# A change to a kernel

A Trainium2 kernel in raw Bass. Each change is traced through the code before it is run; then its result is given, and at the end why.

## The inputs

From the reference program:

~~~python
D_MODEL = 1024
BATCH = 1
SEQ = 256
DEPTH = 1
N_META = 16
CHUNK = 128
PAD = CHUNK - N_META
CONF_WIDTH = D_MODEL
CONF_KERNEL = 31
SSM_INNER = 2 * D_MODEL
SSM_HEAD_DIM = 64
SSM_HEADS = SSM_INNER // SSM_HEAD_DIM
SSM_GROUPS = 4
SSM_STATE = 128
SSM_CONV = 7
XBC_WIDTH = SSM_INNER + 2 * SSM_GROUPS * SSM_STATE
N_BRANCHES = 2
N_EXPERTS = 16
CAPACITY_FACTOR = 2
EXPERT_FF = 2 * D_MODEL
OFF_CONF = 0
OFF_Z = OFF_CONF + 2 * CONF_WIDTH
OFF_XBC = OFF_Z + SSM_INNER
OFF_DT = OFF_XBC + XBC_WIDTH
OFF_GATE = OFF_DT + 2 * SSM_HEADS
IN_WIDTH = OFF_GATE + N_BRANCHES * D_MODEL
EPS = 1e-6
GLA_HEADS = 4
GLA_DK = 64
GLA_DV = 128
GLA_GATE_RANK = 16
GLA_GATE_TEMP = 16.0
GLA_CHUNK = 64
SWA_HEADS = 8
SWA_KV_HEADS = 2
SWA_HEAD_DIM = 64
SWA_WINDOW = 128
SWA_BLOCK = 128
PEER_HEADS = 8
PEER_N_KEYS = 128
PEER_N_EXPERTS = PEER_N_KEYS * PEER_N_KEYS
PEER_QUERY_DIM = 256
PEER_TOPK = 16
PEER_TOKEN_BLOCK = 128
RMS_EPS = 1e-6
GLA_QK_WIDTH = GLA_HEADS * GLA_DK
def setup_inputs(seed=0):
    out = dict(first_inputs(seed))
    for name, value in second_inputs(seed + 1).items():
        if name != "x":
            out[name + "_2"] = value
    return out
def setup_inputs(seed=0):
    import zlib
    import numpy as np
    out = dict(_drawn_inputs(seed))
    spreads = {}
    factors = {'b_conf_dw': 3.736,
     'conf_ln_g': 6.147,
     'conf_ln_b': 6.094,
     'b_ssm_conv': 3.054,
     'ssm_d': 6.537,
     'w_ssm_norm': 4.605,
     'w_norm_ffn': 3.852,
     'norm1_g_2': 7.273,
     'norm2_g_2': 64.0,
     'b_gla_alpha_2': 8.0,
     'gla_norm_g_2': 24.645,
     'swa_sinks_2': 40.28,
     'swa_norm_g_2': 64.0,
     'final_g_2': 8.111}
    for name, (base, spread) in spreads.items():
        noise = np.random.default_rng([zlib.crc32(name.encode()), seed]).standard_normal(out[name].shape)
        drawn = base * np.exp(spread * noise) if base else spread * noise
        out[name] = __import__('jax').numpy.asarray(drawn.astype(out[name].dtype))
    for name, factor in factors.items():
        out[name] = (out[name] * factor).astype(out[name].dtype)
    return out
~~~

## The kernel

This version passes the check below. Parts that the changes do not touch are left out, as marked.

~~~python
from contextlib import ExitStack
import concourse.bass as bass
from concourse import mybir
P = 128
F32 = mybir.dt.float32
F32R = mybir.dt.float32r
U32 = mybir.dt.uint32
ACT = mybir.ActivationFunctionType
ALU = mybir.AluOpType
AX_X = mybir.AxisListType.X
D = 1024
KT = D // P
SEQ = 256
META = 16
T = META + SEQ
TT = ((0, 128), (128, 128), (256, T - 256))
EPS = 1e-6
CONF_TAPS = 31
CONF_PAD = CONF_TAPS // 2
# ... lines 20 to 24 left out
GROUPS = 4
# ... lines 26 to 32 left out
EXPERTS = 16
CAP = 2 * T // EXPERTS
FF = 2 * D
FT = FF // P
FIRST = 1
RING = 4
SLOT = 4096
# ... lines 40 to 50 left out
        self.sem, self.n = sem, 0
# ... lines 52 to 55 left out
    def link(self, eng, ins):
        self.step(ins)
        eng.wait_ge(self.sem, self.n)
# ... lines 59 to 64 left out
        self.freed = {}
# ... lines 66 to 75 left out
    def load(self, sp, i):
        if i >= RING:
            sp.wait_ge(*self.freed[i - RING])
        self.fetch(sp, i)
# ... lines 80 to 94 left out
    neg, exp, w_out, log_out = (s.sem(f"{name}_{k}") for k in ("neg", "exp", "w", "log"))
# ... lines 96 to 120 left out
SCANS = (FWD, BWD)
SCAN_COLS = [sum(n for _, n, _ in scan) for scan in SCANS]
DECAYS = 3
SCAN_ALL = sum(SCAN_COLS)
# ... lines 125 to 127 left out
ADA_AT = 288
# ... lines 129 to 164 left out
def mixer(nc, s):
    w, ps = s.t1, s.ps
    tiles, ada = plan_mixer(s)
    pos = {(kind, m): t for t, (kind, m, _, _) in enumerate(tiles)}
# ... lines 169 to 191 left out
        w.freed[unit] = (ada_done, k + 1)
# ... lines 193 to 213 left out
    with nc.Block() as block:
        @block.gpsimd
        def _(pool):
# ... lines 217 to 225 left out
            pool.affine_select(out=s.since[:, :, :], in_=s.since[:, :, :], compare_op=ALU.is_ge, fill=0.0,
                               base=0, pattern=[[P, len(TT)], [-1, T]], channel_multiplier=1).then_inc(masks, 1)
# ... lines 228 to 235 left out
        def _(sp):
# ... lines 237 to 240 left out
            before = {tiles[pos["ssm", m]][2]: m + 1 for m in range(1, 3)}
            for i in range(len(w.units)):
                w.load(sp, i)
                if i == ada[-1] + RING:
                    sp.wait_ge(ada_out, 1 + HALVES - 8)
                    for q in range(4):
                        sp.dma_start(s.mod48[q // 2:48:2, 64 * (q % 2):64 * (q % 2) + 64], s.modrow[32 * q:32 * q + 1, :, :])\
# ... lines 248 to 268 stand in the diff
            def convolve(padded, out, ms, taps, bias, n_taps, done):
                for j in range(n_taps):
                    for m in ms:
                        tap = taps[:, m * n_taps + j:m * n_taps + j + 1]
                        src = padded[:, m, j:j + T]
                        if j == 0:
                            ins = dve.tensor_scalar(out[:, m, :], src, tap, bias[:, m:m + 1], ALU.mult, ALU.add)
                        else:
                            dve.wait_ge(s.dve.sem, s.dve.n - (len(ms) - 1))
# ... lines 278 to 283 left out
                    if j == n_taps - 2:
                        dve.wait_ge(s.dve.sem, s.dve.n)
# ... lines 286 to 290 left out
            def conv_conf():
                for half in range(2):
# ... lines 293 to 296 left out
                    part = s.cpad[:, 4 * half:4 * half + 4, CONF_PAD:CONF_PAD + T]
# ... lines 298 to 459 left out
            for m in range(KT):
# ... lines 461 to 467 left out
                dve.tensor_tensor(s.u[:, m, :], s.u[:, m, :], s.gates[:, KT + m, :], ALU.add).then_inc(evac_d, 1)
# ... lines 469 to 482 left out
            link(dve.tensor_tensor(s.mod[:, :], ps[:, 3, 0:48], s.col("ada_b"), ALU.add))
            for m in range(KT):
                t = pos["out", m]
                dve.wait_ge(tiled, t + 1)
                dve.tensor_tensor(s.h[:, m, :], s.h[:, m, :], ps[:, t % 2, 0:T], ALU.add).then_inc(evac_d, 1)
                if m + 2 < KT:
                    lower_weights(parts_of[pos["out", m + 2]][0])
# ... lines 490 to 496 stand in the diff
                if t >= 2:
                    pe.wait_ge(*evac[t - 2])
                bank = ps[:, t % 2, :]
                if kind == "dt":
                    for j, (t0, n) in enumerate(TT):
                        for k in range(KT):
                            last = pe.matmul(bank[0:n, j * 64:j * 64 + 64], s.u[:, k, t0:t0 + n], wt[:, k, :],
                                             start=k == 0, stop=k == KT - 1)
                elif kind in ("sum", "var"):
                    pe.wait_ge(*((conf_done, KT) if kind == "sum" else (centred2, 1)))
                    src = s.conf if kind == "sum" else lngrid
                    for k in range(KT):
                        last = pe.matmul(bank[:, 0:T], s.ones[:, :], src[:, k, :], start=k == 0, stop=k == KT - 1)
                elif t not in parts_of:
                    for k in range(KT):
                        last = pe.matmul(bank[:, 0:T], wt[:, k, c:c + P], s.u[:, k, :], start=k == 0, stop=k == KT - 1)
                else:
                    hi, hi_sem, lo, lo_sem = {"conf": (s.conf_hi, c_hi, s.conf_lo, c_lo), "ssm": (s.y_hi, y_hi, s.y_lo, y_lo),
                                              "out": (s.m_hi, m_hi, s.u_lo, m_lo)}.get(kind, (s.u_hi_mid, u_hi, s.u_lo_mid, u_lo))
                    if t == mid[0]:
                        pe.wait_ge(u_lo, 1)
                    for n in parts_of[t]:
                        k0 = parts[n][1]
                        pe.wait_ge(w_hi, n + 1)
                        for src, sem in ((hi, hi_sem), (lo, lo_sem)):
                            for k in range(KT):
                                if m == 0 and t not in mid:
                                    pe.wait_ge(sem, k0 + k + 1)
# ... lines 525 to 530 stand in the diff
                                             start=False, stop=n == parts_of[t][-1] and k == KT - 1)
                last.then_inc(tiled, 1)
            def ada_products(k):
                wt = w.wait(pe, ada[k])
                at = 64 * k if k < 8 else ADA_AT
# ... lines 536 to 538 left out
                if k >= 8:
                    pe.wait_ge(y_out, k - 7)
# ... lines 541 to 554 left out
            def turn_sums():
                pe.wait_ge(sums, 1)
                for j, (t0, n) in enumerate(TT):
                    last = pe.matmul(ps[0:n, 3, 64 * j:64 * j + 64], s.csT[:, t0:t0 + n], s.ident[0:64, 0:64],
                                     is_transpose=True, start=True, stop=True)
# ... lines 560 to 567 left out
            def turn_x(i):
                j, q = i // 4, i % 4
                t0, n = TT[j]
# ... lines 571 to 574 left out
                for r in range(4):
                    last = pe.matmul(ps[0:n, 5 + i % 3, P * r:P * r + P], s.xbc[:, 4 * q + r, t0:t0 + n], s.ident[:, :],
                                     is_transpose=True, start=True, stop=True)
                last.then_inc(xt, 1)
            def rows(h):
# ... lines 580 to 585 left out
            def scan_pair(p):
# ... lines 587 to 589 left out
                for d in range(2):
                    for j, (t0, n) in enumerate(TT):
                        c0, width, at = SCANS[d][j]
# ... lines 593 to 598 left out
            def sum_squares(ms):
                for m in ms:
                    pe.wait_ge(squared, m + 1)
                    pe.matmul(ps[:, 7, 0:T], s.ones[:, :], s.sq[:, m % 4, :], start=m == 0, stop=m == IT - 1,
                              skip_group_check=True).then_inc(y_sum, 1)
# ... lines 604 to 655 left out
            for m in range(KT):
                proj(pos["ssm", m])
                if m == 3:
                    pe.wait_ge(ada_sent, 16 * 4)
# ... lines 660 to 680 stand in the diff
            def round_weights(n):
                act.wait_ge(*w.ready[parts[n][0]])
# ... lines 683 to 685 left out
                act.activation(upper_part(n), weights_of(n), ACT.Copy).then_inc(w_hi, 1)
# ... lines 687 to 718 left out
            def decays(h):
# ... lines 720 to 722 left out
                for d in range(2):
                    for j, (t0, n) in enumerate(TT):
                        c0, width, at = SCANS[d][j]
# ... lines 726 to 822 left out
            act.activation(s.std[:, :], ps[:, 7, 0:T], ACT.Sqrt, bias=s.eps[:, 0:1], scale=1.0 / INNER).then_inc(ystd, 1)
# ... lines 824 to 827 left out
            for m in range(KT):
                for n in parts_of[pos["ssm", m]]:
                    round_weights(n + 2)
                act.wait_ge(evac_d, KT + m + 1)
                act.activation(s.m_hi[:, m, :], s.u[:, m, :], ACT.Copy).then_inc(m_hi, 1)
            for m in range(KT):
                if m + 2 < KT:
                    round_weights(parts_of[pos["out", m + 2]][0])
                act.wait_ge(evac_d, 2 * KT + m + 1)
                act.activation(s.conf[:, m, :], s.h[:, m, :], ACT.Square).then_inc(hsq, 1)
SLOTS = EXPERTS * CAP
HALF = 64
PAIR = HALF + CAP
# ... lines 841 to 855 stand in the diff
    def source(e, u):
        if u < 8:
            rows = (s.d["w_gate"], s.d["w_up"])[u % 2][e, 256 * (u // 2):256 * (u // 2) + 256, :]
# ... lines 859 to 891 stand in the diff
            sp.wait_ge(products, 8 * e + u + 1 + FIRST)
        else:
            sp.wait_ge(down, 4 * e + u - 8 + 1 + FIRST)
# ... lines 895 to 936 stand in the diff
                                last = pe.matmul(s.ps[HALF * j:HALF * j + CAP, 2 * c + u % 2, :],
                                                 s.tokens[:, 2 * (u // 2) + k, :],
# ... lines 939 to 944 stand in the diff
                        last = pe.matmul(s.ps[:, 4, PAIR * q:PAIR * q + PAIR],
                                         s.hidden[:, c, :].rearrange("t (p q) -> t q p", q=4)[:, q, :],
                                         s.ident[0:PAIR, 0:PAIR], is_transpose=True, start=True, stop=True)
                    last.then_inc(turned, 1)
                    pe.wait_ge(turned_out, 2 * e + c + 1)
                    for j in range(2):
                        wd = arrived(pe, e, 8 + 2 * c + j)
                        for q in range(4):
                            for half in range(2):
                                last = pe.matmul(s.ps[HALF * half:HALF * half + CAP, 5, :],
                                                 s.hidden_t[:, c, q, HALF * j:HALF * j + CAP],
                                                 wd[q // 2][:, 1024 * (q % 2) + 512 * half:1024 * (q % 2) + 512 * half + 512],
# ... lines 957 to 1058 stand in the diff
            link(dve.tensor_tensor(exp[:, :, :], ps[:, 7, EXPERTS:4 * EXPERTS].rearrange("p (j e) -> p j e", j=3),
                                   s.row3[:, 0:3].unsqueeze(2).to_broadcast([P, 3, EXPERTS]), ALU.mult))
# ... lines 1061 to 1116 stand in the diff
GLA_BLOCKS = SEQ // GLA_BLOCK
KEPT = [GLA_BLOCK * b * (b + 1) // 2 for b in range(GLA_BLOCKS + 1)]
LIMIT = 80.0
QT = SEQ // P
SWA_HEADS = 8
SWA_ORDER = (0, 4, 1, 5, 2, 6, 3, 7)
def second_mixer(nc, s):
    w, ps, u0, x, m1 = s.w, s.ps, s.in2_first, s.x, s.m1
# ... lines 1125 to 1133 left out
    (squared, gains, summed, var, root, rstd, spread, scaled, normed, x_done, tiled, evac, alpha,
# ... lines 1135 to 1137 left out
     sspread, scat, out, added, x_sq, sum2, root2, rstd2, spread2, scaled2, normed2) = (s.sem(f"mix2_{k}") for k in names)
# ... lines 1139 to 1144 left out
    pos = {(kind, i): t for t, (kind, i, _) in enumerate(tiles)}
    FIRST_TILES = 5
    w.freed[U_QK] = (tiled, FIRST_TILES)
    w.freed[U_MIX] = (tiled, pos["v_swa", 0] + 1)
    w.freed[U_QS] = (tiled, pos["q_swa", 3] + 1)
    w.freed[U_V] = (tiled, pos["v", 1] + 1)
    w.freed[U_R] = (tiled, pos["r", 3] + 1)
# ... lines 1152 to 1184 left out
            def proj(t):
                kind, i, bank = tiles[t]
                before = [q for q in range(t) if tiles[q][2] == bank]
                if before:
                    pe.wait_ge(evac, before[-1] + 1)
                unit = w.wait(pe, {"k_swa": U_MIX, "q_swa": U_QS, "v": U_V, "v_swa": U_MIX, "r": U_R}[kind])
                if kind == "v":
                    for k in range(KT):
                        last = pe.matmul(ps[:, bank, :], m1[:, k, P * i:P * i + P], unit[:, k, :], start=k == 0, stop=k == KT - 1)
                elif kind == "v_swa":
                    for j in range(QT):
                        for k in range(KT):
                            last = pe.matmul(ps[:, bank, P * j:P * j + P], m1[:, k, P * j:P * j + P], unit[:, k, P + 16:2 * P + 16],
                                             start=k == 0, stop=k == KT - 1)
                else:
                    for k in range(KT):
                        last = pe.matmul(ps[:, bank, 0:SEQ], unit[:, k, P * i:P * i + P], m1[:, k, :], start=k == 0, stop=k == KT - 1)
                last.then_inc(tiled, 1)
# ... lines 1203 to 1615 left out
BATCHES = 2
TOKENS = 4
ROWS = 4
HELD = 4
LISTS_AHEAD = 48.0
LISTS_A_KEY = 1.5
SPREAD_A_KEY = 1.5
# ... lines 1623 to 1625 left out
        self.shifted, self.listed, self.hot = [], [], []
def list_work(dve, s, pace, sems):
    scores_out, shifted, exped, lists = sems
    link = lambda ins: s.dve.link(dve, ins)
# ... lines 1630 to 1723 left out
            def rest(i):
                dve.wait_ge(hi_done, i + 1)
                dve.tensor_tensor(s.row_lo[:, i % 2, :], s.rows[i % ROWS], s.row_hi[:, i % 2, :].bitcast(F32),
                                  ALU.subtract).then_inc(lo_done, 1)
# ... lines 1728 to 1803 left out
            def load(i):
                src = s.d["peer_u"][i] if i < KEYS else s.d["peer_v"][:, i - KEYS, :]
                sp.dma_start(s.rows[i % ROWS], src).then_inc(row_in[i % ROWS], 16)
# ... lines 1807 to 2006 left out
        sb = opener(stage)
# ... lines 2008 to 2021 left out
        sb = opener(stage)
# ... lines 2023 to 2039 left out
        s.held, rows = sb("held", [P, HELD, SEQ]), sb("rows", [P, 2, D])
        flat = s.u[:, :, :].rearrange("p k t -> p (k t)")
        s.rows = [rows[:, 0, :], rows[:, 1, :], flat[:, 0:D], flat[:, D:2 * D]]
# ... lines 2043 to 2050 left out
def build_program(nc, d, out):
    s = Core()
    s.nc, s.d, s.out = nc, d, out
    with ExitStack() as whole:
# ... lines 2055 to 2057 left out
        s.sem = lambda name: whole.enter_context(nc.semaphore(name))
        s.ps = whole.enter_context(nc.psum_tensor("ps", [P, 8, 512], F32))
# ... lines 2060 to 2063 left out
        s.ident, s.ones = keep("ident", [P, P]), keep("ones", [P, P])
        s.iota, s.row, s.eps = keep("iota", [P, T]), keep("row", [P, len(TT)]), keep("eps", [P, 1])
        s.std, s.gain, s.mod = keep("std", [P, T]), keep("gain", [P, KT]), keep("mod", [P, 48])
# ... lines 2067 to 2070 left out
        s.lists_t = keep("lists_t", [P, 3, SEQ])
# ... lines 2072 to 2075 left out
        s.w = Weights(ring, [s.sem(f"slot{i}_in") for i in range(RING)])
        s.w_router = opener(first_part)("w_router", [P, KT, EXPERTS])
        flat = s.lists_t[:, :, :].rearrange("p a b -> p (a b)")
        s.diag = [flat[:, P * k:P * k + P] if k < 6 else s.std[:, P * (k - 6):P * (k - 6) + P] for k in range(KT)]
# ... lines 2080 to 2082 left out
        s.sem = stage_sem
        s.expert_in, s.router_in = [s.sem(f"expert_in{q}") for q in range(EXPERT_RING)], s.sem("router_in")
        s.first_in = [s.sem(f"first_in{q}") for q in range(AHEAD)]
        plan_weights(s)
        s.load_expert_unit = expert_loader(s)
        with ExitStack() as early:
# ... lines 2089 to 2102 stand in the diff
                sb2 = opener(inner)
                sb2("cb_parts", [P, GROUPS, SCAN_ALL])
                flat = sb2("xpad_parts", [P, XT * (T + 2 * SSM_PAD)], F32R)
                at = 2 * SLOT - GROUPS * SCAN_ALL
                s.conf_hi = flat[:, at:at + KT * T].rearrange("p (k t) -> p k t", k=KT)
# ... lines 2108 to 2114 left out
            s.t1 = Weights(half.rearrange("p (q n) -> p q n", q=RING), [s.sem(f"column{i}_in") for i in range(RING)], first=3)
# ... lines 2116 to 2134 left out
            s.modrow = sb("modrow", [P, HALVES, 64])
            flat = s.xbc[:, IT:XT, :].rearrange("p k t -> p (k t)")
            s.xd = flat[:, 0:2 * 2 * 3 * P].rearrange("p (b d j c) -> p b d j c", b=2, d=2, j=3)
            s.mod48 = flat[0:48, 12 * P:13 * P]
            mixer(nc, s)
# ... lines 2140 to 2160 stand in the diff
        second_block(nc, s, opener, first_part)
def plan_weights(s):
    w, d = s.w, s.d
# ... lines 2164 to 2223 left out
~~~

## The check

Each version is built for the chip and then run in the instruction-level simulator with its race detector on. The run must end, and the outputs must be finite and agree with the reference within bounds. A version can fail by a data race, a semaphore race, a deadlock, NaN or inf, wrong values, a read of memory that it has not written, or a refusal by the build. The simulator fills memory that was never written with NaN and refuses most reads of bytes that still belong to an earlier tile.

## Change 1, to the kernel above

~~~diff
--- before.py
+++ after.py
@@ -248,21 +248,21 @@
                           .then_inc(ada_sent, 16)
                 if i in before:
                     sp.wait_ge(pair_done, PAIRS)
-                    s.load_expert_unit(sp, 0, AHEAD + before[i])
+                    s.load_expert_unit(sp, 0, before[i])
                 if i == tiles[pos["conf", 0]][2]:
                     sp.dma_start(s.w_router[:, :, :], s.d["w_router"].rearrange("(k p) e -> p k e", p=P)).then_inc(s.router_in, 16)
             sp.wait_ge(tiled, pos["ssm", KT - 1] + 1)
-            for u in range(AHEAD - 1):
+            s.load_expert_unit(sp, 0, 0)
+            for r in range(2):
                 for part in range(2):
-                    s.load_expert_unit(sp, 0, u, part)
-            s.load_expert_unit(sp, 0, AHEAD - 1, 0)
-            s.load_expert_unit(sp, 0, AHEAD)
+                    s.load_expert_unit(sp, 0, FIRST_ROOM + r, part)
+            s.load_expert_unit(sp, 0, FIRST_ROOM + 2, 0)
             sp.wait_ge(tiled, pos["out", 3] + 1)
-            s.load_expert_unit(sp, 0, AHEAD + 4)
+            s.load_expert_unit(sp, 0, 4)
             sp.wait_ge(tiled, pos["out", 7] + 1)
-            s.load_expert_unit(sp, 0, AHEAD - 1, 1)
-            s.load_expert_unit(sp, 0, AHEAD + 1)
-            s.load_expert_unit(sp, 0, AHEAD + 5)
+            s.load_expert_unit(sp, 0, 1)
+            s.load_expert_unit(sp, 0, 5)
+            s.load_expert_unit(sp, 0, FIRST_ROOM + 2, 1)
         @block.vector
         def _(dve):
             link = lambda ins: s.dve.link(dve, ins)
@@ -490,7 +490,7 @@
             dve.wait_ge(evac_d, 3 * KT)
         @block.tensor
         def _(pe):
-            def proj(t):
+            def proj(t, before_lower=None):
                 kind, m, unit, c = tiles[t]
                 if unit is not None:
                     wt = w.wait(pe, unit)
@@ -525,6 +525,8 @@
                                 last = pe.matmul(bank[:, 0:T], upper_part(n)[:, k, :], src[:, k0 + k, :],
                                                  start=src is hi and k0 + k == 0, stop=False)
                         last.then_inc(hi_used, 1)
+                        if before_lower is not None:
+                            before_lower()
                         pe.wait_ge(w_lo, n + 1)
                         for k in range(KT):
                             last = pe.matmul(bank[:, 0:T], weights_of(n, s.t1_lower)[:, k, :], hi[:, k0 + k, :],
@@ -660,21 +662,22 @@
                     pe.matmul(ps[:, 3, 0:48], s.mod48[0:48, :], s.ident[0:48, 0:48], is_transpose=True,
                               start=True, stop=True).then_inc(ada_t, 1)
             def norm_sums(m):
-                pe.wait_ge(hsq, m + 1)
+                pe.wait_ge(evac_d, 2 * KT + m + 1)
                 if m == 0:
                     pe.wait_ge(ystd, 1)
                     pe.wait_ge(router, 1)
                 for j, (t0, n) in enumerate(TT):
-                    pe.matmul(ps[0:n, 7, j:j + 1], s.conf[:, m, t0:t0 + n], s.ones[:, 0:1], start=m == 0 and j == 0,
-                              stop=False, skip_group_check=True)
+                    pe.matmul(ps[0:n, 7, EXPERTS * (j + 1):EXPERTS * (j + 2)], s.h[:, m, t0:t0 + n], s.w_router[:, m, :],
+                              start=m == 0 and j == 0, stop=False, skip_group_check=True)
+                pe.wait_ge(hsq, m + 1)
                 for j, (t0, n) in enumerate(TT):
-                    pe.matmul(ps[0:n, 7, EXPERTS * (j + 1):EXPERTS * (j + 2)], s.h[:, m, t0:t0 + n], s.w_router[:, m, :],
-                              start=False, stop=m == KT - 1, skip_group_check=True)
-            for m in range(KT):
+                    pe.matmul(ps[0:n, 7, j:j + 1], s.conf[:, m, t0:t0 + n], s.ones[:, 0:1], start=False,
+                              stop=m == KT - 1, skip_group_check=True)
+            for m in range(KT - 1):
                 proj(pos["out", m])
-                if m >= 2:
-                    norm_sums(m - 2)
-            norm_sums(KT - 2)
+                if m >= 1:
+                    norm_sums(m - 1)
+            proj(pos["out", KT - 1], before_lower=lambda: norm_sums(KT - 2))
             norm_sums(KT - 1)
         @block.scalar
         def _(act):
@@ -841,15 +844,18 @@
 ROUNDS = -(-CAP // 8)
 EXPERT_RING = 6
 AHEAD = 3
-SMALL_ROOMS = 1056
+FIRST_ROOM = 6
+BELOW_ROOMS = 9376
 UNITS = 12
+def in_room(e, u):
+    return isinstance(e, int) and e == 0 and FIRST_ROOM <= u < FIRST_ROOM + AHEAD
 def expert_place(e, u):
-    q = (u + EXPERT_RING - AHEAD) % EXPERT_RING
-    return q, UNITS // EXPERT_RING * e + (u - AHEAD) // EXPERT_RING + 1
+    i = UNITS * e + u - (AHEAD if UNITS * e + u >= FIRST_ROOM + AHEAD else 0)
+    return i % EXPERT_RING, i // EXPERT_RING + 1
 def expert_rows(s, e, u):
-    if isinstance(e, int) and UNITS * e + u < AHEAD:
-        return s.first_rows[u]
-    q = expert_place(0, u)[0]
+    if in_room(e, u):
+        return s.first_rows[u - FIRST_ROOM]
+    q = expert_place(e if isinstance(e, int) else 1, u)[0]
     slot = s.extra[:, q - 2, :] if q in (2, 3) else s.w.slots[:, (q + 2) % EXPERT_RING, :]
     return [slot[:, 2048 * k:2048 * k + 2048] for k in range(2)]
 def expert_loader(s):
@@ -859,33 +865,38 @@
             return rows.rearrange("(p k) f -> p k f", k=2)
         return s.d["w_down"][e, 512 * (u - 8):512 * (u - 8) + 512, :].rearrange("(p k n) m -> p k (n m)", k=2, n=2)
     def load(sp, e, u, part=None):
-        if UNITS * e + u < AHEAD:
-            sp.dma_start(s.first_rows[u][part], source(e, u)[:, part, :]).then_inc(s.first_in[u], 16)
+        if in_room(e, u):
+            r = u - FIRST_ROOM
+            sp.dma_start(s.first_rows[r][part], source(e, u)[:, part, :]).then_inc(s.first_in[r], 16)
         else:
             q = expert_place(e, u)[0]
             slot = s.extra[:, q - 2, :] if q in (2, 3) else s.w.slots[:, (q + 2) % EXPERT_RING, :]
             sp.dma_start(slot.rearrange("p (k f) -> p k f", k=2), source(e, u)).then_inc(s.expert_in[q], 16)
     return load
 def experts(nc, s):
-    names = ("rstd3", "std3", "shifted", "exp", "aff", "turned", "lists", "lists_t", "index_rows", "onehot", "tok", "tok_zero",
-             "tok_out", "tok_rest", "gathered", "gathered_out", "cleared")
-    (rstd3, std3, shifted, exped, aff_ready, turned_aff, lists, lists_t, index_rows, onehot_ready, tok, tok_zero,
-     tok_out, tok_rest, gathered, gathered_out, cleared) = (s.sem(f"route_{k}") for k in names)
-    names = ("picked", "products", "silu", "hidden", "turned", "turned_out", "down", "y", "onehot", "scattered", "added")
-    (picked, products, silu, hidden, turned, turned_out, down, y_out, onehot, scattered, added) = (
-        s.sem(f"expert_{k}") for k in names)
+    names = ("rstd3", "std3", "shifted", "exp", "aff", "turned", "aff_t", "placed", "place_t", "marked", "tok", "tok_zero",
+             "tok_out", "slot_at")
+    (rstd3, std3, shifted, exped, aff_ready, turned_aff, aff_t_out, placed, place_t, marked, tok, tok_zero,
+     tok_out, slot_at) = (s.sem(f"route_{k}") for k in names)
+    names = ("hot", "gathered", "tokens", "pick_row", "rows", "products", "silu", "hidden", "turned", "turned_out", "down", "y",
+             "matched", "spread", "scattered", "added", "cleared")
+    (hot, gathered, tokens_in, pick_row, rows_out, products, silu, hidden, turned, turned_out, down, y_out,
+     matched, spread, scattered, added, cleared) = (s.sem(f"expert_{k}") for k in names)
     w, load, ps, aff, exp = s.w, s.load_expert_unit, s.ps, s.aff, s.aff_exp
-    HALF_SLOTS = SLOTS // 2
+    place_cols = ps[:, 7, 0:3 * EXPERTS].rearrange("p (j e) -> p j e", j=3)
     def by_block(bank, r):
         return bank.rearrange("t (b k s p) -> t b k s p", b=2, k=2, s=2)[:, r // 2, :, r % 2, :]
-    def tok_part(part, j, q):
-        return part[0:TT[j][1], j, 512 * q:512 * q + 512]
+    def gathered_at(half):
+        return s.ps[:, 6 + half, T:T + 4 * CAP]
     def arrived(pe, e, u):
-        if isinstance(e, int) and UNITS * e + u < AHEAD:
-            pe.wait_ge(s.first_in[u], 32)
+        if in_room(e, u):
+            pe.wait_ge(s.first_in[u - FIRST_ROOM], 32)
+        elif isinstance(e, int):
+            q, count = expert_place(e, u)
+            pe.wait_ge(s.expert_in[q], 16 * count)
         else:
-            q, count = expert_place(0, u)
-            pe.wait_ge(s.expert_in[q], 16 * (UNITS // EXPERT_RING) * e + 16 * count)
+            q, count = expert_place(1, u)
+            pe.wait_ge(s.expert_in[q], 16 * (UNITS // EXPERT_RING) * e + 16 * (count - UNITS // EXPERT_RING))
         return expert_rows(s, e, u)
     def freed(sp, e, u):
         if u < 8:
@@ -895,42 +906,46 @@
     with nc.Block() as block:
         @block.sync
         def _(sp):
-            for i in range(AHEAD, UNITS * EXPERTS - EXPERT_RING):
-                freed(sp, i // UNITS, i % UNITS)
-                load(sp, (i + EXPERT_RING) // UNITS, (i + EXPERT_RING) % UNITS)
+            ringed = [(e, u) for e in range(EXPERTS) for u in range(UNITS) if not in_room(e, u)]
+            for i in range(len(ringed) - EXPERT_RING):
+                freed(sp, *ringed[i])
+                load(sp, *ringed[i + EXPERT_RING])
             for i in range(4):
                 freed(sp, EXPERTS - 1, 7 + i)
                 w.fetch(sp, s.in2_first + i)
         @block.gpsimd
         def _(pool):
-            def pick(half, e):
-                pool.wait_ge(products, 8 * e + 8 * EXPERTS // 2 * half + FIRST)
-                pool.tensor_copy(s.tokens[:, :, :], s.picked[half][:, :, bass.ds(e * CAP, CAP)]).then_inc(picked, 1)
-            for part in (s.tok_hi, s.tok_lo):
-                pool.memset(part[:, 2, :].bitcast(F32), 0.0).then_inc(tok_zero, 1)
-            pool.wait_ge(gathered_out, KT)
-            with pool.Fori(0, EXPERTS // 2) as e:
-                pick(0, e)
-            pool.wait_ge(gathered_out, 2 * KT)
-            with pool.Fori(0, EXPERTS // 2) as e:
-                pick(1, e)
+            def mark_row(e):
+                pool.wait_ge(rows_out, e)
+                pool.tensor_copy(s.pick_row[:, :], s.ident[0:EXPERTS, bass.ds(e, 1)].to_broadcast([EXPERTS, PAIR]))\
+                    .then_inc(pick_row, 1)
+            def mark_tokens(e):
+                pool.wait_ge(gathered, 2 * e)
+                pool.tensor_copy(s.hot[:, :, :], s.onehot[:, :, bass.ds(e * CAP, CAP)]).then_inc(hot, 1)
+            pool.memset(s.tok[:, 2, :], 0.0).then_inc(tok_zero, 1)
+            pool.tensor_copy(s.pick_row[:, :], s.ident[0:EXPERTS, 0:1].to_broadcast([EXPERTS, PAIR])).then_inc(pick_row, 1)
+            pool.wait_ge(marked, 2)
+            mark_tokens(1)
+            with pool.Fori(1, EXPERTS - 1) as e:
+                mark_row(e)
+                mark_tokens(e + 1)
+            mark_row(EXPERTS - 1)
         @block.tensor
         def _(pe):
-            def gather(half):
-                for m in range(KT):
-                    i = KT * half + m
-                    if i >= 2:
-                        pe.wait_ge(gathered_out, i - 1)
-                    for j in range(3):
-                        for part in (s.tok_hi, s.tok_lo):
-                            last = pe.matmul(ps[:, 6 + i % 2, 0:HALF_SLOTS], part[:, j, P * m:P * m + P],
-                                             s.onehot[:, j, HALF_SLOTS * half:HALF_SLOTS * (half + 1)],
-                                             start=j == 0 and part is s.tok_hi, stop=j == 2 and part is s.tok_lo)
+            def gather(e):
+                pe.wait_ge(hot, e + 1)
+                for half in range(2):
+                    for m in range(4):
+                        for j in range(3):
+                            last = pe.matmul(gathered_at(half)[:, CAP * m:CAP * m + CAP],
+                                             s.tok[:, j, P * (4 * half + m):P * (4 * half + m) + P], s.hot[:, j, :],
+                                             start=j == 0, stop=j == 2)
                     last.then_inc(gathered, 1)
-            def expert(e):
-                pe.wait_ge(picked, e + 1)
+            def expert(e, gather_next=True):
                 for u in range(8):
                     rows = arrived(pe, e, u)
+                    if u % 4 == 0:
+                        pe.wait_ge(tokens_in, 2 * e + u // 4 + 1)
                     for k in range(2):
                         for c in range(2):
                             for j in range(2):
@@ -939,6 +954,13 @@
                                                  rows[k][:, 1024 * c + 512 * j:1024 * c + 512 * j + 512],
                                                  start=u < 2 and k == 0, stop=u >= 6 and k == 1)
                     last.then_inc(products, 1)
+                if gather_next:
+                    gather(e + 1)
+                pe.wait_ge(pick_row, e + 1)
+                pe.wait_ge(added, KT * e + FIRST)
+                for bank, values in ((6, s.place_at), (7, s.aff_t)):
+                    last = pe.matmul(s.ps[0:PAIR, bank, 0:T], s.pick_row[:, :], values[:, :], start=True, stop=True)
+                last.then_inc(rows_out, 1)
                 for c in range(2):
                     pe.wait_ge(hidden, 2 * e + c + 1 + FIRST)
                     for q in range(4):
@@ -957,102 +979,104 @@
                                                  start=c + j + q == 0, stop=c == 1 and j == 1 and q == 3)
                         last.then_inc(down, 1)
                 pe.wait_ge(y_out, e + 1)
-                pe.wait_ge(onehot, e + 1)
+                pe.wait_ge(spread, e + 1)
                 for m in range(KT):
                     r = HALF * (m // 4)
                     pe.wait_ge(added, KT * e + max(m - 1, 0) + FIRST)
                     pe.matmul(s.ps[:, 6 + m % 2, 0:T], s.y[r:r + CAP, P * (m % 4):P * (m % 4) + P],
                               s.spread[r:r + CAP, :], start=True, stop=True).then_inc(scattered, 1)
+            def turn_tokens(i):
+                j, q = i // 2, i % 2
+                t0, n = TT[j]
+                for r in range(4):
+                    k = 4 * q + r
+                    last = pe.matmul(by_block(ps[0:n, i, :], r), s.h[:, k, t0:t0 + n],
+                                     s.diag[k].rearrange("q (p k) -> q k p", k=2), start=True, stop=True)
+                last.then_inc(tok, 1)
             for sem in (products, turned, down, scattered):
                 pe.sem_inc(sem, FIRST)
-            for j, (t0, n) in enumerate(TT):
-                for q in range(2):
-                    for r in range(4):
-                        k = 4 * q + r
-                        last = pe.matmul(by_block(ps[0:n, 2 * j + q, :], r), s.h[:, k, t0:t0 + n],
-                                         s.diag[k].rearrange("q (p k) -> q k p", k=2), start=True, stop=True)
-                    last.then_inc(tok, 1)
+            for i in range(3):
+                turn_tokens(i)
             pe.wait_ge(aff_ready, 1)
             for j, (t0, n) in enumerate(TT):
                 last = pe.matmul(ps[0:EXPERTS, 6, t0:t0 + n], aff[0:n, j, :], s.ident[0:n, 0:n],
                                  is_transpose=True, start=True, stop=True)
             last.then_inc(turned_aff, 1)
-            pe.wait_ge(lists, 1)
-            pe.wait_ge(tok_out, 2)
-            pe.wait_ge(tok_rest, 2)
-            for half in range(2):
-                pe.matmul(ps[:, half, 0:HALF_SLOTS], s.ones[0:EXPERTS, :], s.apart[:, HALF_SLOTS * half:HALF_SLOTS * (half + 1)],
-                          start=True, stop=True).then_inc(index_rows, 1)
-            pe.wait_ge(lists, 2)
-            pe.wait_ge(tok_out, 3)
-            pe.wait_ge(tok_rest, 3)
-            for q, rows in enumerate((s.index2, s.aff2)):
-                last = pe.matmul(ps[0:PAIR, 2, EXPERTS * q:EXPERTS * q + EXPERTS], rows[:, :],
-                                 s.ident[0:EXPERTS, 0:EXPERTS], is_transpose=True, start=True, stop=True)
-            last.then_inc(lists_t, 1)
-            pe.wait_ge(tok_zero, 2)
-            pe.wait_ge(tok_rest, 6)
-            pe.wait_ge(onehot_ready, 1)
+            for i in range(3, 6):
+                turn_tokens(i)
+            pe.wait_ge(placed, 1)
+            for j, (t0, n) in enumerate(TT):
+                last = pe.matmul(place_cols[0:n, j, :], s.place_at[:, t0:t0 + n], s.ident[0:EXPERTS, 0:EXPERTS],
+                                 is_transpose=True, start=True, stop=True)
+            last.then_inc(place_t, 1)
+            pe.wait_ge(tok_zero, 1)
+            pe.wait_ge(tok_out, 6)
             gather(0)
             pe.wait_ge(cleared, 1)
+            pe.wait_ge(marked, 2)
+            pe.wait_ge(aff_t_out, 1)
             expert(0)
-            pe.wait_ge(added, KT + FIRST)
-            pe.wait_ge(onehot_ready, 2)
-            gather(1)
-            pe.wait_ge(gathered_out, 2 * KT)
-            with pe.Fori(1, EXPERTS) as e:
+            with pe.Fori(1, EXPERTS - 1) as e:
                 expert(e)
+            expert(EXPERTS - 1, gather_next=False)
         @block.scalar
         def _(act):
-            def store_picked(half):
-                for m in range(KT):
-                    i = KT * half + m
-                    act.wait_ge(gathered, i + 1)
-                    act.activation(s.picked[half][:, m, :],
-                                   ps[:, 6 + i % 2, 0:HALF_SLOTS], ACT.Copy).then_inc(gathered_out, 1)
-            def expert(e):
+            def store_tokens(e):
+                for half in range(2):
+                    act.wait_ge(gathered, 2 * e + half + 1)
+                    act.activation(s.tokens[:, 4 * half:4 * half + 4, :], gathered_at(half).rearrange("p (m c) -> p m c", m=4),
+                                   ACT.Copy).then_inc(tokens_in, 1)
+            def expert(e, gather_next=True):
                 for c in range(2):
                     act.wait_ge(products, 8 * e + 7 + FIRST)
                     act.wait_ge(hidden, 2 * e + FIRST)
                     act.activation(s.silu[:, c, :], s.ps[0:PAIR, 2 * c, :], ACT.Silu).then_inc(silu, 1)
+                if gather_next:
+                    store_tokens(e + 1)
                 act.wait_ge(down, 4 * e + 4 + FIRST)
                 act.wait_ge(scattered, KT * e + FIRST)
                 act.activation(s.y[:, :], s.ps[0:PAIR, 5, :], ACT.Copy).then_inc(y_out, 1)
             act.activation(s.row3[:, 0:3], ps[:, 7, 0:3], ACT.Sqrt, bias=s.eps[:, 0:1], scale=1.0 / D).then_inc(std3, 1)
-            act.wait_ge(rstd3, 1)
+            act.activation(s.slot_at[:, 1:2], s.eps[:, 0:1], ACT.Exp)
+            act.wait_ge(shifted, 1)
+            act.activation(exp[:, :, :], exp[:, :, :], ACT.Exp).then_inc(exped, 1)
             for i in range(6):
                 j, q, n = i // 2, i % 2, TT[i // 2][1]
-                if i == 1:
-                    act.wait_ge(shifted, 1)
-                    act.activation(exp[:, :, :], exp[:, :, :], ACT.Exp).then_inc(exped, 1)
                 if j == 2:
-                    act.wait_ge(tok_zero, 2)
+                    act.wait_ge(tok_zero, 1)
                 act.wait_ge(tok, i + 1)
-                act.activation(tok_part(s.tok_hi, j, q), ps[0:n, i, :], ACT.Copy, scale=s.row3[0:n, j:j + 1])\
+                act.activation(s.tok[0:n, j, 512 * q:512 * q + 512], ps[0:n, i, :], ACT.Copy, scale=s.row3[0:n, j:j + 1])\
                    .then_inc(tok_out, 1)
-            store_picked(0)
+            store_tokens(0)
             expert(0)
-            store_picked(1)
-            with act.Fori(1, EXPERTS) as e:
+            with act.Fori(1, EXPERTS - 1) as e:
                 expert(e)
+            expert(EXPERTS - 1, gather_next=False)
         @block.vector
         def _(dve):
             link = lambda ins: s.dve.link(dve, ins)
-            def rest(i):
-                j, q, n = i // 2, i % 2, TT[i // 2][1]
-                dve.wait_ge(tok_out, i + 1)
-                dve.scalar_tensor_tensor(tok_part(s.tok_lo, j, q), ps[0:n, i, :], s.row3[0:n, j:j + 1],
-                                         tok_part(s.tok_hi, j, q).bitcast(F32), ALU.mult, ALU.subtract).then_inc(tok_rest, 1)
-            def mark(half):
-                dve.wait_ge(index_rows, half + 1)
-                for j in range(3):
-                    last = dve.tensor_scalar(s.onehot[:, j, HALF_SLOTS * half:HALF_SLOTS * (half + 1)],
-                                             ps[:, half, 0:HALF_SLOTS], s.row[:, j:j + 1], None, ALU.is_equal)
-                last.then_inc(onehot_ready, 1)
+            def expert(e):
+                for c in range(2):
+                    dve.wait_ge(silu, 2 * e + c + 1)
+                    dve.wait_ge(products, 8 * e + 8 + FIRST)
+                    dve.wait_ge(turned, 2 * e + FIRST)
+                    dve.tensor_tensor(s.hidden[:, c, :], s.silu[:, c, :], s.ps[0:PAIR, 2 * c + 1, :], ALU.mult)\
+                       .then_inc(hidden, 1)
+                dve.wait_ge(rows_out, e + 1)
+                dve.wait_ge(scattered, KT * e + FIRST)
+                dve.tensor_scalar(s.spread[:, :], s.ps[0:PAIR, 6, 0:T], s.slot_at[0:PAIR, 0:1], None, ALU.is_equal).then_inc(matched, 1)
+                dve.wait_ge(matched, e + 1)
+                dve.tensor_tensor(s.spread[:, :], s.spread[:, :], s.ps[0:PAIR, 7, 0:T], ALU.mult).then_inc(spread, 1)
+                for c in range(2):
+                    dve.wait_ge(turned, 2 * e + c + 1 + FIRST)
+                    dve.wait_ge(down, 4 * e + FIRST)
+                    dve.tensor_copy(s.hidden_t[:, c, :, :], s.ps[:, 4, 0:4 * PAIR].rearrange("p (q t) -> p q t", q=4))\
+                       .then_inc(turned_out, 1)
+                for m in range(KT):
+                    dve.wait_ge(scattered, KT * e + m + 1 + FIRST)
+                    dve.tensor_tensor(s.h[:, m, :], s.h[:, m, :], s.ps[:, 6 + m % 2, 0:T], ALU.add).then_inc(added, 1)
             for sem in (hidden, added):
                 dve.sem_inc(sem, FIRST)
-            dve.memset(s.index2[:, :], -1.0)
-            link(dve.memset(s.aff2[:, :], 0.0))
             dve.wait_ge(std3, 1)
             dve.reciprocal(s.row3[:, 0:3], s.row3[:, 0:3]).then_inc(rstd3, 1)
             dve.wait_ge(rstd3, 1)
@@ -1061,56 +1085,41 @@
             link(dve.tensor_reduce(s.row3[:, 3:6], exp[:, :, :], AX_X, ALU.max))
             dve.tensor_tensor(exp[:, :, :], exp[:, :, :], s.row3[:, 3:6].unsqueeze(2).to_broadcast([P, 3, EXPERTS]),
                               ALU.subtract).then_inc(shifted, 1)
-            rest(0)
+            dve.memset(ps[:, 7, 0:3 * EXPERTS], 0.0)
+            dve.tensor_scalar(s.row3[:, 6:7], s.row[:, 0:1], float(HALF), -float(HALF), ALU.is_ge, ALU.mult)
             dve.wait_ge(exped, 1)
             link(dve.tensor_reduce(s.row3[:, 3:6], exp[:, :, :], AX_X, ALU.add))
             link(dve.reciprocal(s.row3[:, 3:6], s.row3[:, 3:6]))
             dve.tensor_tensor(aff[:, :, :], exp[:, :, :], s.row3[:, 3:6].unsqueeze(2).to_broadcast([P, 3, EXPERTS]),
                               ALU.mult).then_inc(aff_ready, 1)
-            for i in range(1, 4):
-                rest(i)
+            dve.scalar_tensor_tensor(s.slot_at[:, 0:1], s.row[:, 0:1], 1.0, s.row3[:, 6:7], ALU.add, ALU.add).then_inc(slot_at, 1)
             dve.wait_ge(turned_aff, 1)
-            link(dve.tensor_copy(s.work[:, :], ps[0:EXPERTS, 6, 0:T]))
+            values = ps[0:EXPERTS, 6, 0:T]
             for r in range(ROUNDS):
                 at = slice(8 * r, 8 * r + 8)
-                link(dve.max(s.top[:, at], s.work[:, :]))
-                link(dve.max_index(s.top_at[:, at], s.top[:, at], s.work[:, :]))
-                if r + 1 < ROUNDS:
-                    link(dve.match_replace(s.work[:, :], s.top[:, at], s.work[:, :], -1.0))
-            link(dve.tensor_copy(s.index2[:, 0:CAP], s.top_at[:, 0:CAP]))
-            dve.tensor_tensor(s.apart.rearrange("e (f c) -> e f c", f=EXPERTS),
-                              s.index2[:, 0:CAP].unsqueeze(1).to_broadcast([EXPERTS, EXPERTS, CAP]),
-                              s.ident[0:EXPERTS, 0:EXPERTS].unsqueeze(2).to_broadcast([EXPERTS, EXPERTS, CAP]), ALU.mult)\
-               .then_inc(lists, 1)
-            for c in (0, HALF):
-                if c:
-                    dve.tensor_copy(s.index2[:, c:c + CAP], s.top_at[:, 0:CAP])
-                last = dve.tensor_copy(s.aff2[:, c:c + CAP], s.top[:, 0:CAP])
-            last.then_inc(lists, 1)
-            rest(4)
-            rest(5)
-            mark(0)
-            mark(1)
-            dve.wait_ge(lists_t, 1)
-            link(dve.tensor_copy(s.list_t[:, :], ps[0:PAIR, 2, 0:2 * EXPERTS]))
+                link(dve.max(s.top[:, at], values))
+                if r == ROUNDS - 1:
+                    link(dve.memset(s.top[:, CAP:8 * ROUNDS], -1.0))
+                link(dve.match_replace(s.work[:, :], s.top[:, at], values, -1.0))
+                values = s.work[:, :]
+            link(dve.tensor_scalar(s.picked[:, :], s.work[:, :], -1.0, None, ALU.is_equal))
+            link(dve.tensor_tensor_scan(s.rank[:, :], s.picked[:, :], s.picked[:, :], 0.0, ALU.add, ALU.max))
+            dve.tensor_tensor(s.place_at[:, :], s.rank[:, :], s.picked[:, :], ALU.mult).then_inc(placed, 1)
+            dve.tensor_copy(s.aff_t[:, :], ps[0:EXPERTS, 6, 0:T]).then_inc(aff_t_out, 1)
+            dve.wait_ge(place_t, 1)
+            dve.tensor_tensor(s.hot[:, :, :], place_cols[:, :, 0:1].to_broadcast([P, 3, CAP]),
+                              s.iota[:, 1:CAP + 1].unsqueeze(1).to_broadcast([P, 3, CAP]), ALU.is_equal).then_inc(hot, 1)
+            dve.wait_ge(tok_out, 6)
             dve.memset(ps[:, 0:6, :], 0.0).then_inc(cleared, 1)
-            with dve.Fori(0, EXPERTS) as e:
-                dve.wait_ge(scattered, KT * e + FIRST)
-                dve.tensor_scalar(s.spread[:, :], s.iota[0:PAIR, :], s.list_t[:, bass.ds(e, 1)],
-                                  s.list_t[:, bass.ds(e + EXPERTS, 1)], ALU.is_equal, ALU.mult).then_inc(onehot, 1)
-                for c in range(2):
-                    dve.wait_ge(silu, 2 * e + c + 1)
-                    dve.wait_ge(products, 8 * e + 8 + FIRST)
-                    dve.wait_ge(turned, 2 * e + FIRST)
-                    dve.tensor_tensor(s.hidden[:, c, :], s.silu[:, c, :], s.ps[0:PAIR, 2 * c + 1, :], ALU.mult)\
-                       .then_inc(hidden, 1)
-                    dve.wait_ge(turned, 2 * e + c + 1 + FIRST)
-                    dve.wait_ge(down, 4 * e + FIRST)
-                    dve.tensor_copy(s.hidden_t[:, c, :, :], s.ps[:, 4, 0:4 * PAIR].rearrange("p (q t) -> p q t", q=4))\
-                       .then_inc(turned_out, 1)
-                for m in range(KT):
-                    dve.wait_ge(scattered, KT * e + m + 1 + FIRST)
-                    dve.tensor_tensor(s.h[:, m, :], s.h[:, m, :], s.ps[:, 6 + m % 2, 0:T], ALU.add).then_inc(added, 1)
+            for j in range(3):
+                last = dve.tensor_tensor(s.onehot[:, j, CAP:SLOTS].rearrange("p (e c) -> p e c", c=CAP),
+                                         place_cols[:, j, 1:EXPERTS].unsqueeze(2).to_broadcast([P, EXPERTS - 1, CAP]),
+                                         s.iota[:, 1:CAP + 1].unsqueeze(1).to_broadcast([P, EXPERTS - 1, CAP]), ALU.is_equal)
+            last.then_inc(marked, 2)
+            dve.wait_ge(slot_at, 1)
+            expert(0)
+            with dve.Fori(1, EXPERTS) as e:
+                expert(e)
             dve.wait_ge(added, KT * EXPERTS + FIRST)
 GLA_HEADS, GLA_DK, GLA_DV = 4, 64, 128
 GLA_BLOCK = 16
@@ -2089,14 +2098,11 @@
             s.extra = opener(early)("extra_early", [P, EXPERT_RING - RING, SLOT])
         with ExitStack() as ahead:
             sb = opener(ahead)
-            above = (EXPERT_RING - RING) * SLOT + 6 * D + KT * (SLOTS // 2) + SMALL_ROOMS
-            sb("room_above", [P, above])
-            s.first_room, picked = sb("first_room", [P, SLOT]), sb("picked_1", [P, KT, SLOTS // 2])
-            s.picked = [None, picked]
-            second = [picked[:, :, :].rearrange("p k t -> p (k t)"), s.u[:, :, :].rearrange("p k t -> p (k t)")]
+            sb("room_above", [P, (EXPERT_RING - RING) * SLOT + BELOW_ROOMS])
+            s.first_room, room = sb("first_room", [P, SLOT]), sb("half_room", [P, 2176])
             last_room = sb("last_room", [P, SLOT])
-            s.first_rows = [[room[:, 2048 * k:2048 * k + 2048] for k in range(2)] for room in (s.first_room, last_room)]
-            s.first_rows += [[rows[:, 0:2048] for rows in second]]
+            s.first_rows = [[room_[:, 2048 * k:2048 * k + 2048] for k in range(2)] for room_ in (s.first_room, last_room)]
+            s.first_rows += [[room[:, 0:2048], s.u[:, :, :].rearrange("p k t -> p (k t)")[:, 0:2048]]]
         with ExitStack() as stage:
             sb = opener(stage)
             with ExitStack() as inner:
@@ -2140,21 +2146,20 @@
         with ExitStack() as stage:
             sb = opener(stage)
             sb("extra_room", [P, EXPERT_RING - RING, SLOT])
-            s.tok_hi, s.tok_lo = sb("tok_hi", [P, 3, D], F32R), sb("tok_lo", [P, 3, D], F32R)
-            s.picked[0] = sb("picked_0", [P, KT, SLOTS // 2])
-            s.list_t = sb("list_t", [PAIR, 2 * EXPERTS])
-            s.aff, s.aff_exp, s.row3 = sb("aff", [P, 3, EXPERTS]), sb("aff_exp", [P, 3, EXPERTS]), sb("row3", [P, 6])
-            s.index2, s.aff2 = sb("index2", [EXPERTS, PAIR]), sb("aff2", [EXPERTS, PAIR])
-            s.work = s.std[0:EXPERTS, :]
-            s.top, s.top_at = sb("top", [EXPERTS, 8 * ROUNDS]), sb("top_at", [EXPERTS, 8 * ROUNDS], U32)
+            s.tok = sb("tok", [P, 3, D])
+            s.onehot, s.hot = sb("onehot", [P, 3, SLOTS]), sb("hot", [P, 3, CAP])
             s.tokens, s.spread = sb("tokens", [P, KT, CAP]), sb("spread", [PAIR, T])
-            sb("small_rest", [P, 88])
-            sb("first_rooms", [P, 2 * SLOT + KT * (SLOTS // 2)])
+            s.aff, s.aff_exp, s.row3 = sb("aff", [P, 3, EXPERTS]), sb("aff_exp", [P, 3, EXPERTS]), sb("row3", [P, 8])
+            s.top, s.picked, s.rank = sb("top", [EXPERTS, 8 * ROUNDS]), sb("picked", [EXPERTS, T]), sb("rank", [EXPERTS, T])
+            s.work = sb("replaced", [EXPERTS, T])
+            s.place_at, s.aff_t = sb("place_at", [EXPERTS, T]), sb("aff_t", [EXPERTS, T])
+            s.pick_row, s.slot_at = sb("pick_row", [EXPERTS, PAIR]), sb("slot_at", [P, 2])
+            used = 3 * D + 3 * SLOTS + 104 + KT * CAP + T + 48 + 48 + 8 + 40 + 5 * T + 104 + 8
+            sb("below_rooms", [P, BELOW_ROOMS - used])
+            sb("first_rooms", [P, 2 * SLOT + 2176])
             s.silu, s.hidden = (s.first_room[0:PAIR, 1024 * i:1024 * i + 1024].rearrange("p (c n) -> p c n", c=2) for i in range(2))
             s.hidden_t = s.first_room[:, 2048:2048 + 8 * PAIR].rearrange("p (c q t) -> p c q t", c=2, q=4)
             s.y = s.first_room[0:PAIR, 2048 + 8 * PAIR:2560 + 8 * PAIR]
-            s.onehot = sb("onehot", [P, 3, SLOTS], F32R)
-            s.apart = s.lists_t[:, :, :].rearrange("p a b -> p (a b)")[0:EXPERTS, 0:SLOTS]
             experts(nc, s)
         nc.clear_and_free_semaphores(list(stage_sems))
         nc.all_engine_barrier()
~~~

### Trace

1. Hunks in order.
 - SP in `mixer`: expert-0 units renumbered. Units 2, 3, 0, 4, 1, 5 go to ring slots and 6, 7, 8 to the early rooms.
 - `proj`: `before_lower` callback after `hi_used`.
 - `norm_sums`: router product before the square sum, in bank 7; the last-but-one call moves inside `proj(out 7)`.
 - `expert_place`, `in_room`, `expert_rows`, `load`, `arrived`: new ring arithmetic.
 - `experts`: lists and index rows replaced by `place_at`, `hot`, `pick_row`, `slot_at`. Gather is per expert, into columns 272:408 of banks 6 and 7.
 - Engine bodies: new semaphores `hot`, `tokens_in`, `pick_row`, `rows_out`, `matched`, `spread`, `marked`.
 - Layout: `BELOW_ROOMS`, `half_room`, new stage buffers.

2. Layout. Early: 8192+9376 = 17568 columns above `first_room`. Old: 8192+6144+8*272+1056 = 17568, the same, and 2176 replaces `picked_1`. Stage: 3072+1632+104+272+272+48+48+8+40+1360+104+8 = 6968, remainder 2408, total 9376. The 104 for 102 and 98, and the 8 for 2, are rounding to 32 bytes. The old sum 32+48+48+8+104+104+40+40+272+272+88 = 1056 uses the same rounding. `first_rooms` therefore covers exactly the preloaded rooms.

3. Ring. Units 0..5 have q = 0..5, count 1. Units 6..8 are rooms. (0,9) gives i=6, q=0, count 2. `ringed[6]` is (0,9) and is loaded after `freed` on unit 0, so slots agree. Dynamic e=1, u=0: i=9, q=3, count 2; the wait is 32*1+16*(2-2) = 32, correct. e=15 is an int: i=177, q=3, count 30, or 480; the dynamic formula also gives 480. The tail frees units 7..10 of expert 15: i=184..187, q=4,5,0,1, ring slots 0..3, matching `w.fetch`. Preloads hit the same slots at the same points as before: old unit 3 and new unit 0 both have q=0, old 7 and new 4 have q=4, old 4 and new 1 have q=1, old 8 and new 5 have q=5.

4. Does scratch destroy room unit 6? `s.silu` lies in `first_room` 0:1024. ACT waits `products, 8 * e + 7 + FIRST` = 8, meaning units 0..6 are done. Unit 6 has been read. Hidden waits for all eight. Unit 8 sits in `half_room` and `s.u`, untouched. Closed.

5. `norm_sums`. The first start now covers 128 partitions of bank 7 at columns 16:32 and clears the bits. Later columns overwrite on first write, then add, as the Trainium skill's PSUM page states. `proj(out 7)` calls the callback once per part; out tiles are addressed elsewhere by `parts_of[...][0]`, consistent with one part. It needs `hsq` 7, from ACT iteration 6, and that needs the DVE add of m=6, which precedes tile 7. `w_lo` for tile 7 was prepared at m=5. No cycle shows.

6. Top-34 selection. CAP=34, ROUNDS=5. The last round sets `top[:,34:40]` to -1 after the max, linked, so those six only match entries already -1. `work` is -1 at exactly 34 tokens, because affinities are non-negative. The scan gives max(state+p, p), a running count, so `place_at` is 1..34 or 0. First-round values are in PSUM and are the only PSUM tensor input of each instruction. `work` left `s.std`, which matters: `turn_tokens(3..5)` still reads `diag[6:8]` in `s.std` after `aff_ready`. The new buffer removes that overlap.

7. Slots. `row3[:,6]` is -64 for p>=64, else 0; `slot_at` is p+1 or p-63. Partition 64 gives 1 and 97 gives 34; 34..63 give 35..64 and match nothing. The early unlinked write of `row3[:,6]` precedes several linked DVE instructions and a semaphore wait before its reader. ACT's dummy Exp writes `slot_at` column 1 only, DVE column 0.

8. Unwritten memory. `place_cols` rows 16..127 for j=2: `dve.memset(ps[:, 7, 0:3 * EXPERTS], 0.0)` covers them. It follows linked reads of that bank and precedes `placed`. `tok[:,2,:]` is zeroed on Pool; ACT waits `tok_zero` before writing its 16 rows. Banks 0..5 are zeroed after `tok_out` 6, and `cleared` gates `expert(0)`. Rows in banks 6 and 7 fill all 98 partitions, since `pick_row` has 98 columns. Closed.

9. Semaphore trips. `hot`: DVE makes 1; Pool waits `marked` 2 and `gathered` 2, makes 2, then PE's gather(1) needs 2. Pool cannot satisfy the first wait, since `gathered` 2 depends on it. Pool e=1: `rows_out` 1, `pick_row` becomes 2, `gathered` 4, `hot` becomes 3; expert 1 needs `pick_row` 2 and `hot` 3. Last: e=14 makes `hot` 16 and gather(15) needs 16; `mark_row(15)` makes `pick_row` 16, which expert 15 needs. ACT stores 0..15 match gathers 0..15. `then_inc(marked, 2)` adds two at once; the skill's overview says compute semaphores go by 1, while a later line only says they can. A small refusal risk remains.

10. Token reuse. `store_tokens(e+1)` waits for gather(e+1), which PE issues after all eight products of e. PE matmuls complete in program order by the TensorE page, so `tokens` is no longer being read. Units 0..3 use indices 0..3 and wait half 0; units 4..7 wait half 1. `spread` waits `scattered, KT*e+FIRST`, so the previous scatters have finished. The compare-to-multiply step waits `matched`.

11. Cycle per expert. DVE does hidden 0, 1, then spread, then `hidden_t`. PE issues rows before the transposes, so DVE's `rows_out` wait is met before PE needs `turned_out`. `y` on ACT follows the store, whose gather precedes it on PE. No deadlock.

12. Bank sharing. Does gather(e+1) meet DVE's adds of expert e-1 in banks 6 and 7? PE has waited only for seven of those eight reads when it issues the last scatter, and no `added` wait precedes gather(e+1). Bytes differ (0:272 against 272:408), but the PSUM page says colliding in a bank at a different address still counts. In time, 64 wide fp32 products stand between. ACT's read of bank 7 columns 272:408 against the next rows write has only the bank-6 rows product between them. `onehot` reads bank 7 columns 0:48 after a 3072-element memset, while gather(0) half 1 and ACT's store may use bank 7. No semaphore closes these; they depend on timing. By bytes there is no race: rows wait `added, KT * e + FIRST`, `marked` and `aff_t_out`.

13. Weighing. The arithmetic, ring, layout and counts all close. Left are the bank-level overlaps of step 12, possible rather than certain, then the increment of two. The riskiest new access is the rows product over banks 6 and 7; for its bytes it is closed by `pe.wait_ge(added, KT * e + FIRST)`. The forecast is a pass, with a bank conflict as the main alternative.

Verdict before the run: it passes the check (chance of passing: 69 in 100).

### Result

The version failed with a data race.

~~~text
PsumBankConflict: PSUM bank conflict (core 0): PE WRITE(ps) and the earlier DVE READ(ps) both use PSUM bank 7, partitions 0-31, and nothing orders them: the earlier instruction is DVE instruction #760 and engine PE is only synchronized with DVE instructions through #756.
Prior Instruction I-6844 : DVE TensorTensor out=[dt.float32@onehot_set+1122:[[1632, 128], [1, 510]]] in=[dt.float32@ps_set+3617:[[4096, 128], [1, 15], [0, 34]], dt.float32@iota_set+1:[[272, 128], [0, 15], [1, 34]]] op=AluOpType.is_equal  update:S[route_marked]+=2
Current Instruction I-6162 :  PE Matmult out=[dt.float32@ps_set+3856:[[4096, 128], [1, 34]]] in=[dt.float32@hot_set:[[102, 128], [1, 34]], dt.float32@tok_set+512:[[3072, 128], [1, 128]]] start_tensor_calc=True stop_tensor_calc=False tile_size=(128, 128) tile_position=(0, 0) 
~~~

## Trying a fix

Step 12 found this: DVE #760 is the `onehot` write for j=2 (ps 3617, bank 7 column 33), and I-6162 is `gather(0)` half 1 (3856, column 272). The `marked` wait comes too late; the step's `added` and ACT-read overlaps need waits too.

~~~diff
--- before.py
+++ after.py
@@ -955,8 +955,9 @@
                                                  start=u < 2 and k == 0, stop=u >= 6 and k == 1)
                     last.then_inc(products, 1)
+                pe.wait_ge(added, KT * e + FIRST)
                 if gather_next:
                     gather(e + 1)
+                    pe.wait_ge(tokens_in, 2 * e + 4)
                 pe.wait_ge(pick_row, e + 1)
-                pe.wait_ge(added, KT * e + FIRST)
                 for bank, values in ((6, s.place_at), (7, s.aff_t)):
                     last = pe.matmul(s.ps[0:PAIR, bank, 0:T], s.pick_row[:, :], values[:, :], start=True, stop=True)
@@ -1012,7 +1013,7 @@
             pe.wait_ge(tok_zero, 1)
             pe.wait_ge(tok_out, 6)
+            pe.wait_ge(marked, 2)
             gather(0)
             pe.wait_ge(cleared, 1)
-            pe.wait_ge(marked, 2)
             pe.wait_ge(aff_t_out, 1)
             expert(0)
~~~

`marked` depends on no gather, so waiting for it first cannot deadlock. The `added` count covers experts before e, whose scatters PE has issued. `tokens_in` reaches 2e+4 after `store_tokens(e + 1)`, which needs only that gather and the earlier `silu` work. Banks 6 and 7 then pass from engine to engine under a semaphore. What remains is a later fault in the expert loop or the numerical result, neither yet reached; a pass is likelier. Chance of passing: 82 in 100.

The patched version passed the check.

The run confirms that the patched version is ordered as checked and its values agree; it was not run on a chip. This cures the reported fault. It gives up overlap of `gather(0)` with the memset and `onehot` compares, and of later gathers with the previous adds. The `added` and `tokens_in` waits were not tested alone. "needs only that gather" is too narrow: `y` of expert e-1 also precedes the store on ACT.

## Why change 1 failed

The deciding rule, in the PSUM page of the Trainium skill, goes by bank and 32-partition quadrant, not by address. Before the change `mark` read banks 0 and 1, and `gather(0)` waited `onehot_ready`; no gather ran inside `expert`.

A chip does not arbitrate or stall here: that page reports `PSUM_COLLISION` and wrong data for disjoint columns when the accesses overlap in time. Whether the long memset keeps them apart was not run.

The trace in hindsight. Step 12 wrote "No semaphore closes these; they depend on timing". Step 13 then ranked the overlaps "possible rather than certain" and forecast a pass, as if a time gap or disjoint bytes would satisfy the check. The stated check lists races, and the `hot` increment standing before the `onehot` loop already shows the missing order. Step 13 also called the rows product the riskiest new access, but the access that the run refused was in `gather(0)`.

Step 12 also miscounts. The last scatter, m = 7, waits `KT * e + max(m - 1, 0) + FIRST`, which with the starting `FIRST` means six of eight adds, not seven. Two adds, one in each bank, were therefore unordered with the gather that PE issues in the next expert. By the same bank rule that overlap, and ACT's store against the rows products, were unordered pairs too, though the failing run stopped before either. The patched version orders both.

The doubt in step 9 over `then_inc(marked, 2)` is settled for the simulator, since the patched version keeps it.

To carry over. When a change makes one engine access a PSUM bank that another engine may still read or write, find the semaphore that orders each pair by bank and quadrant; an unordered pair is a failure of this check, however far apart the columns or the expected times.
